# A change to a kernel

A Trainium2 kernel in raw Bass. Each change is traced through the code before it is run; then its result is given, and at the end why.

## The inputs

From the reference program:

~~~python
D_MODEL = 1024
BATCH = 1
SEQ = 1024
DEPTH = 2
N_MEM = 256
EPS = 1e-6
CHUNK = 64
CONV_W = 4
GLA_HEADS = 4
GLA_DK = 64
GLA_DV = 128
GLA_KEY = GLA_HEADS * GLA_DK
GLA_VAL = GLA_HEADS * GLA_DV
GLA_GATE_RANK = 16
GLA_GATE_NORM = 16.0
LRU_WIDTH = D_MODEL // 2
LRU_BLOCKS = 4
LRU_BLOCK = LRU_WIDTH // LRU_BLOCKS
LRU_C = 8.0
AB_IN = 2 * GLA_KEY + 2 * GLA_VAL + GLA_GATE_RANK + 2 * LRU_WIDTH
AB_MIX = GLA_VAL + LRU_WIDTH
GDN_HEADS = 8
GDN_DK = 128
GDN_DV = 128
GDN_KEY = GDN_HEADS * GDN_DK
GDN_VAL = GDN_HEADS * GDN_DV
GDN_CONV_CH = 2 * GDN_KEY + GDN_VAL
GDN_IN = GDN_CONV_CH + GDN_VAL + 2 * GDN_HEADS
XA_HEADS = 4
XA_DH = D_MODEL // XA_HEADS
D_FF = 4 * D_MODEL
N_EVEN = (DEPTH + 1) // 2
N_ODD = DEPTH // 2
kernel_name = "hybrid_gla_rglru_gdn_memxattn_block"
F32 = jnp.float32
~~~

The reference program's inputs, by name, type and shape:

~~~text
x: float32 [1, 1024, 1024]
mem: float32 [1, 256, 1024]
mix_pre_g: float32 [2, 1024]
mix_post_g: float32 [2, 1024]
ab_w_in: float32 [1, 1024, 2576]
gla_gk_w2: float32 [1, 16, 256]
gla_gk_b: float32 [1, 256]
gla_norm_g: float32 [1, 128]
lru_conv_w: float32 [1, 4, 512]
lru_conv_b: float32 [1, 512]
lru_w_a: float32 [1, 4, 128, 128]
lru_b_a: float32 [1, 512]
lru_w_x: float32 [1, 4, 128, 128]
lru_b_x: float32 [1, 512]
lru_lambda: float32 [1, 512]
ab_w_out: float32 [1, 1024, 1024]
gdn_w_in: float32 [1, 1024, 4112]
gdn_conv_w: float32 [1, 4, 3072]
gdn_a_log: float32 [1, 8]
gdn_dt_bias: float32 [1, 8]
gdn_norm_g: float32 [1, 128]
gdn_w_out: float32 [1, 1024, 1024]
xa_pre_g: float32 [2, 1024]
xa_mem_g: float32 [2, 1024]
xa_post_g: float32 [2, 1024]
xa_w_q: float32 [2, 1024, 1024]
xa_w_kv: float32 [2, 1024, 2048]
xa_w_o: float32 [2, 1024, 1024]
mlp_pre_g: float32 [2, 1024]
mlp_post_g: float32 [2, 1024]
mlp_w1: float32 [2, 1024, 4096]
mlp_w2: float32 [2, 4096, 1024]
~~~

## The kernel

This version passes the check below. Parts that the changes do not touch are left out, as marked.

~~~python
from contextlib import ExitStack
import concourse.bass as bass
from concourse import mybir
F32 = mybir.dt.float32
F32R = mybir.dt.float32r
U8 = mybir.dt.uint8
ALU = mybir.AluOpType
ACT = mybir.ActivationFunctionType
AX_X = mybir.AxisListType.X
ds = bass.ds
P = 128
D = 1024
SEQ = 1024
KT = D // P
HALF = 512
N_MEM = 256
CH = 128
NCH = SEQ // CH
LEVELS = 7
EPS = 1e-6
GLA_H, GLA_DK = 4, 64
LRU_T = 4
# ... lines 23 to 27 left out
MLP_G, MLP_T = 8, 4
# ... lines 29 to 34 left out
N_COL = sum(k for _, k in VECTORS)
class Steps:
    AHEAD = 2
    def __init__(self, sem, names):
        self.sem, self.names, self.next = sem, names.split(), 0
    def credit(self, eng):
        self.eng = eng
        eng.sem_inc(self.sem, self.AHEAD * len(self.names))
    def at(self, name, i=0):
        return (i + self.AHEAD) * len(self.names) + (self.names.index(name) + 1)
    def done(self, ins, name, i=None):
        assert self.names[self.next] == name, (self.names[self.next], name)
        self.next = (self.next + 1) % len(self.names)
        ins.then_inc(self.sem, 1)
        if i is not None:
            self.eng.wait_ge(self.sem, self.at(name, i))
class Chain:
    def __init__(self, eng, sem):
        self.eng, self.sem, self.base, self.k = eng, sem, 0, 0
# ... lines 54 to 57 left out
    def loop(self, n, per, body):
        base, self.k = self.base + self.k, 0
        with self.eng.Fori(0, n) as i:
            self.base = i * per + base if per else base
            body(i)
            assert self.k == per, (self.k, per)
        self.base, self.k = base + n * per, 0
def schedule():
    plan, after = {}, []
    unit = 0
# ... lines 68 to 76 left out
    for layer in range(2):
# ... lines 78 to 89 left out
def build(nc, xT, memT, wstream, lru_w, gk_w2, pvec_in, consts_in, masks_in, outT):
    plan, after = schedule()
# ... lines 92 to 94 left out
    with ExitStack() as ctx:
        def place(name, kib, shape, dt):
            return nc.alloc_sbuf_tensor_at(name, shape, dt, offset=base + int(kib * 1024))
        def sem(name):
            return ctx.enter_context(nc.semaphore(name))
# ... lines 100 to 108 left out
        work = place("work", 126, [P, 20, SEQ], F32)
        hid = place("hid", 126 + 8 * 4, [P, MLP_T, 2, SEQ], F32R)
        memhl = place("memhl", 126 + 12 * 4, [P, 2, KT * N_MEM], F32R)
        ps = ctx.enter_context(nc.psum_tensor("ps", [P, 8, HALF], F32))
        qkvz = nc.dram_tensor("qkvz", [4, GDN_H, P, SEQ], F32, kind="Internal").ap()
        ident, ones, tri = consts[:, 0:P], consts[:, P:2 * P], consts[:, 2 * P:3 * P]
        one_col, eps_col = pvec[:, N_COL:N_COL + 1], pvec[:, N_COL + 1:N_COL + 2]
# ... lines 116 to 118 left out
        def unit(t, n=1):
            return flat(work[:, t:t + n, :])
# ... lines 121 to 126 left out
        def part(t, hl):
            return act[:, ds(t, 1), hl, :].rearrange("p a n -> p (a n)")
        def bank(b, n=1):
            return flat(ps[:, b:b + n, :])
        def slot(u):
            return bank(2 * (u % 2), 2)
        def col(name, k=0):
            return pvec[:, ds(k + COL[name], 1)]
        def over(ap, n):
            return ap.unsqueeze(2).to_broadcast([P, ap.shape[1], n])
        def every(ap, n):
            return ap.unsqueeze(1).to_broadcast([P, n, ap.shape[1]])
# ... lines 139 to 146 left out
        act_chain, dve_chain = sem("act_chain"), sem("dve_chain")
# ... lines 148 to 151 left out
        hi_ready, act_ready = sem("hi_ready"), sem("act_ready")
# ... lines 153 to 157 left out
        xpe = Steps(sem("xa_pe"), "S0 T0 S1 V0 T1 V1")
        xact = Steps(sem("xa_act"), "E0 P0 E1 P1")
        xdve = Steps(sem("xa_dve"), "M0 N0 M1 O0 N1 O1")
        mlp_sq, hid_hi, hid_ready = sem("mlp_sq"), sem("hid_hi"), sem("hid_ready")
        mlp_acc = sem("mlp_acc")
        lru_conv, lru_lam, lru_in = sem("lru_conv"), sem("lru_lam"), sem("lru_in")
# ... lines 164 to 170 stand in the diff
        gpe = Steps(sem("gla_pe"), "tr L0 L1 L2 L3 o s")
        o_sq, o_stat, o_rstd, o_n = sem("o_sq"), sem("o_stat"), sem("o_rstd"), sem("o_n")
        conv_done, silu_done = sem("conv_done"), sem("silu_done")
        stored = [sem("stored0"), sem("stored1")]
        loaded = [sem(f"loaded_{k}") for k in "qkvz"]
        ba_t, ba_copy, ba_sig, ba_x, ba_exp, ba_g, ba_cum, ba_done = (
            sem("ba_t"), sem("ba_copy"), sem("ba_sig"), sem("ba_x"), sem("ba_exp"), sem("ba_g"), sem("ba_cum"),
            sem("ba_done"))
        inv = range(LEVELS - 1)
        ppe = Steps(sem("gdn_prep_pe"), "grow kt nrm knt vt g qk z " +
                    " ".join(f"q{n}0 q{n}1 x{n}0 x{n}1" for n in inv))
        fpe = Steps(sem("gdn_fin_pe"), "ks vn o su ot")
        pact = Steps(sem("gdn_prep_act"), "sqk sqq rk eg L LT sc knt z " + " ".join(f"q{n}0 q{n}1" for n in inv))
        fact = Steps(sem("gdn_fin_act"), "vn osq ro hi")
        ppool = Steps(sem("gdn_prep_pool"), "L qg kd")
        pdve = Steps(sem("gdn_prep_dve"), "dg m kn vb mn x0 beg at " + " ".join(f"x{n}0 x{n}1" for n in inv))
        fdve = Steps(sem("gdn_fin_dve"), "r o1 s ss o2 res lo")
        out_done = sem("out_done")
        def in_lin(first, *shape):
            n = 1
            for k in shape:
                n *= k
            names = "abc"[:len(shape)]
            return lin[:, first:first + n].rearrange(f"p ({' '.join(names)}) -> p {' '.join(names)}",
                                                     **dict(zip(names, shape)))
        W2, W4 = 2 * CH, 4 * CH
        gla = {
            "E": [in_lin(j * 9 * W2, 9, 2, CH) for j in range(2)],
            "QZ": [in_lin(18 * W2 + j * W4, 4, CH) for j in range(2)],
            "AT": in_lin(18 * W2 + 2 * W4, 4, CH),
            "ktok": in_lin(18 * W2 + 3 * W4, 2, CH),
            "vtok": in_lin(19 * W2 + 3 * W4, 4, CH),
            "S": in_lin(19 * W2 + 4 * W4, 2, P),
            "VS": [in_lin(20 * W2 + (4 + j) * W4, 4, CH) for j in range(2)],
            "KS": [unit(18)[:, j * W2:(j + 1) * W2].rearrange("p (h n) -> p h n", h=2) for j in range(2)],
            "QS": [unit(18)[:, (2 + j) * W2:(3 + j) * W2].rearrange("p (h n) -> p h n", h=2) for j in range(2)],
            "decay": [small[:, 308 + 2 * j:310 + 2 * j].unsqueeze(2) for j in range(2)],
        }
# ... lines 209 to 214 stand in the diff
            both(NCH - 2, False)
            finish(NCH - 1)
        def chunks(link, prepare, finish, per):
            prepare(0, 0)
            def body(i):
                for j in range(2):
                    prepare(2 * i + (j + 1), 1 - j)
                    finish(2 * i + j, j)
            link.loop(NCH // 2 - 1, per, body)
            prepare(NCH - 1, 1)
            finish(NCH - 2, 0)
            finish(NCH - 1, 1)
        block = ctx.enter_context(nc.Block())
        @block.sync
        def _(sp):
# ... lines 230 to 235 left out
            with sp.Fori(0, NB // 2) as i:
                for j in range(2):
                    sp.wait_ge(w_split, 2 * i + (j + 1))
                    sp.dma_start(wraw[:, j, :], wstream[ds(2 * i + j, 1), :, :].rearrange("b p n -> (b p) n")) \
# ... lines 240 to 245 left out
        def _(pool):
            def split(n, arrived, hi_n, used):
# ... lines 248 to 250 left out
                nc.gpsimd.tensor_tensor(whl[:, j, 0, :], wraw[:, j, :], one_col.to_broadcast([P, D]),
                                        ALU.mult).then_inc(w_hi, 1)
                pool.wait_ge(w_hi, hi_n)
                nc.gpsimd.tensor_tensor(whl[:, j, 1, :], wraw[:, j, :], whl[:, j, 0, :].bitcast(F32),
                                        ALU.subtract).then_inc(w_split, 1)
            def one(n):
                split(n, 16 * (n // 2 + 1), n + 1, (after[n - 2] if n >= 2 else n - 1) + CREDIT)
            def run(n0, cnt):
                one(n0)
                one(n0 + 1)
                with pool.Fori(0, (cnt - 2) // 2) as i:
                    for n in (n0 + 2, n0 + 3):
                        split(n, 16 * i + 16 * (n // 2 + 1), 2 * i + (n + 1), 2 * i + (after[n - 2] + CREDIT))
                for n in range(n0 + cnt // 2 * 2, n0 + cnt):
                    one(n)
            def mlp(n0):
                per = 2 * MLP_T
                for n in range(n0, n0 + per):
                    one(n)
                with pool.Fori(0, MLP_G - 1) as g:
# ... lines 271 to 276 stand in the diff
                pool.wait_ge(fpe.sem, fpe.at("su", p - 1))
                ppool.done(nc.gpsimd.tensor_tensor(unit(18), unit(4), unit(0), ALU.mult), "qg")
                pool.wait_ge(pact.sem, pact.at("sc", p))
                pool.wait_ge(pdve.sem, pdve.at("kn", p))
# ... lines 281 to 291 stand in the diff
                    with pool.Fori(0, NCH) as p:
                        gdn(p)
                run(plan[f"out{layer}"][0], KT)
                run(plan[f"kv{layer}"][0], 2 * KT)
                run(plan[f"xq{layer}"][0], 2 * KT)
                mlp(plan[f"mlp{layer}"][0])
        @block.scalar
        def _(eng):
            A = nc.scalar.activation
            link = Chain(eng, act_chain)
            count = {"square": 0, "hi": 0, "norm": 0}
# ... lines 303 to 308 left out
            def squares_from(src, ready=None):
                n0 = KT * count["square"]
                count["square"] += 1
# ... lines 312 to 316 left out
                link.loop(KT // 2, 0, body)
            def rstd():
                count["norm"] += 1
                eng.wait_ge(stat_done, count["norm"])
                link(A(unit(RSTD), bank(4, 2), ACT.Ln, scale=1.0 / D, bias=eps_col))
                A(unit(RSTD), unit(RSTD), ACT.Exp, scale=-0.5).then_inc(rstd_ready, 1)
            def hi_normed():
# ... lines 324 to 326 left out
                def body(i):
                    for j in range(2):
                        eng.wait_ge(xn_ready, 2 * i + (n0 + j + 1))
                        met()
                        A(part(2 * i + j, 0), unit(SQ + j), ACT.Copy).then_inc(hi_ready, 1)
                link.loop(KT // 2, 0, body)
            def evacuate(u, u_static, out, func=ACT.Copy, **kw):
                eng.wait_ge(unit_done, u + (1 + CREDIT))
                return A(out, slot(u_static), func, **kw).then_inc(evac, 1)
            def out_epilogue(u0):
                n0 = KT * count["square"]
                count["square"] += 1
                def body(i):
                    for j in range(2):
                        eng.wait_ge(unit_done, 2 * i + (u0 + j + 1 + CREDIT))
                        square(slot(u0 + j), n0, i, j)
                        A(tile(work, 2 * i + j), slot(u0 + j), ACT.Copy).then_inc(evac, 1)
                link.loop(KT // 2, 0, body)
            def mem_norm(layer):
# ... lines 346 to 350 left out
                A(small[:, 0:N_MEM], small[:, 0:N_MEM], ACT.Exp, scale=-0.5).then_inc(mem_rstd, 1)
                eng.wait_ge(mem_n, layer + 1)
                A(memhl[:, 0, :], unit(8, 2), ACT.Copy).then_inc(mem_hi, 1)
            def residual_squares_and_kv(layer, h0):
                u0 = plan[f"kv{layer}"][1]
# ... lines 356 to 359 left out
                def body(i):
                    for j in range(2):
                        for k in (2 * j, 2 * j + 1):
                            eng.wait_ge(unit_done, 4 * i + (u0 + k + 1 + CREDIT))
# ... lines 364 to 369 left out
            def attention(layer):
                u0 = plan[f"xq{layer}"][1]
# ... lines 372 to 377 left out
                def body(h):
# ... lines 379 to 382 left out
                    A(vh, v[:, :, ds(h * N_MEM, N_MEM)], ACT.Copy).then_inc(head_ready, 1)
                    for e in range(2):
                        eng.wait_ge(xdve.sem, xdve.at(f"M{e}", k))
# ... lines 386 to 394 left out
            def split_hi(layer):
                count["hi"] += 1
                eng.wait_ge(xdve.sem, xdve.at("O1", XA_H * (layer + 1) - 1))
                def body(i):
                    for j in range(2):
                        A(part(2 * i + j, 0), tile(work, 2 * i + j), ACT.Copy).then_inc(hi_ready, 1)
                link.loop(KT // 2, 0, body)
            def mlp(layer):
                u0 = plan[f"mlp{layer}"][1]
# ... lines 404 to 422 left out
            def mixer0():
                ua, ub = plan["mix0a"][1], plan["mix0b"][1]
                R, I = (lambda t: lin[:, t * SEQ:(t + 1) * SEQ]), (lambda t: lin[:, (4 + t) * SEQ:(5 + t) * SEQ])
                link(A(small[:, 284:288], pvec[:, COL["lru_lambda"]:COL["lru_lambda"] + 4], ACT.Abs))
                A(small[:, 284:288], small[:, 284:288], ACT.Exp, scale=-1.0).then_inc(lam_exp, 1)
# ... lines 428 to 438 left out
                for hp in range(2):
# ... lines 440 to 446 left out
                    A(unit(18), unit(18), ACT.Ln, bias=one_col).then_inc(gk_log, 1)
                eng.wait_ge(lru_conv, LRU_T)
# ... lines 449 to 451 left out
                for t in range(LRU_T):
                    eng.wait_ge(lru_in, t + 1)
                    A(unit(t), R(t), ACT.Exp, scale=small[:, 300 + t:301 + t])
                    A(R(t), R(t), ACT.Tanh, scale=small[:, 304 + t:305 + t]).then_inc(lru_decay, 1)
                for t in range(GLA_H):
                    evacuate(ub + 4 + t, ub + 4 + t, unit(12 + t), ACT.Silu)
                for t in range(LRU_T):
                    eng.wait_ge(lru_gain, t + 1)
                    A(R(t), R(t), ACT.Sqrt).then_inc(lru_root, 1)
                eng.wait_ge(lru_y, LRU_T)
                for t in range(2):
                    evacuate(ub + 8 + t, ub + 8 + t, unit(4 + t), scale=float(GLA_DK) ** -0.5)
# ... lines 464 to 466 left out
                def prepare(c, j):
                    e, vs, ks = gla["E"][j], gla["VS"][j], gla["KS"][j]
                    eng.wait_ge(gpe.sem, gpe.at("L3", c - 2))
                    met()
                    A(vs, work[:, 8:12, ds(c * CH, CH)], ACT.Copy)
                    A(gla["QS"][j], work[:, 4:6, ds(c * CH, CH)], ACT.Copy)
                    gexp.done(A(ks, work[:, 6:8, ds(c * CH, CH)], ACT.Copy), "stage", c)
                    eng.wait_ge(gprep.sem, gprep.at("sub", c))
                    eng.wait_ge(gsel.sem, gsel.at("S", c - 2))
                    A(e[:, 0:8], e[:, 0:8], ACT.Exp)
                    A(e[:, 8], work[:, 16:18, ds(c * CH, CH)], ACT.Exp)
                    gexp.done(A(gla["decay"][j], work[:, 16:18, ds(c * CH + (CH - 1), 1)], ACT.Exp), "exp", c)
                def finish(c, j):
                    eng.wait_ge(gpe.sem, gpe.at("tr", c))
                    A(gla["ktok"], bank(5)[:, 0:2 * P].rearrange("p (h n) -> p h n", h=2), ACT.Copy)
                    gev.done(A(gla["vtok"], bank(4).rearrange("p (h n) -> p h n", h=4), ACT.Copy), "tr", c)
                    eng.wait_ge(gpe.sem, gpe.at("o", c))
# ... lines 484 to 493 stand in the diff
                for h in range(GLA_H):
# ... lines 495 to 501 stand in the diff
                    A(part(LRU_T + h, 0), unit(8 + h), ACT.Copy).then_inc(hi_ready, 1)
                eng.wait_ge(act_ready, 2 * KT)
            def mixer1():
                u0 = plan["mix1"][1]
                eng.sem_inc(stored[0], 16)
                eng.sem_inc(stored[1], 16)
                eng.sem_inc(silu_done, 3)
                def store(kind, h, s):
                    eng.dma_start(qkvz[kind, ds(h, 1), :, :].rearrange("h p n -> (h p) n"),
                                  unit(2 + s)).then_inc(stored[s], 16)
                def body(h):
# ... lines 513 to 518 left out
                    evacuate(4 * h + u0, u0, unit(0))
                    evacuate(4 * h + (u0 + 1), u0 + 1, unit(1))
                    silu(0, 0, 0)
                    evacuate(4 * h + (u0 + 2), u0 + 2, unit(0))
                    silu(1, 1, 0)
                    eng.wait_ge(stored[0], 32 * h + 32)
                    evacuate(4 * h + (u0 + 3), u0 + 3, unit(2), ACT.Silu)
                    eng.wait_ge(evac, 4 * h + (u0 + 4 + CREDIT))
                    store(3, h, 0)
                    silu(2, 1, 1)
                link.loop(GDN_H, 0, body)
                ub = u0 + 4 * GDN_H
                evacuate(ub, ub, unit(7))
                eng.wait_ge(ba_copy, 1)
                beta = small[:, 64:128].rearrange("p (c h) -> p c h", c=NCH)
# ... lines 534 to 545 left out
                def loads(p):
                    eng.wait_ge(pdve.sem, pdve.at("at", p - 1))
# ... lines 548 to 550 left out
                def squares(p):
                    eng.wait_ge(ppe.sem, ppe.at(f"x{LEVELS - 2}1", p - 1))
                    eng.wait_ge(pdve.sem, pdve.at("dg", p))
# ... lines 554 to 563 left out
                def decays(p):
                    eng.wait_ge(pdve.sem, pdve.at("m", p))
# ... lines 566 to 573 left out
                def output_norm(c):
                    eng.wait_ge(fdve.sem, fdve.at("o1", c))
                    eng.wait_ge(fpe.sem, fpe.at("su", c))
                    fact.done(A(unit(16), unit(19), ACT.Square), "osq", c)
                    eng.wait_ge(fdve.sem, fdve.at("ss", c))
# ... lines 579 to 583 left out
                def level(p, n):
# ... lines 585 to 587 left out
                def result_hi(c):
                    eng.wait_ge(fdve.sem, fdve.at("res", c))
                    met()
                    fact.done(A(act[:, :, 0, ds(c * CH, CH)], heads(19), ACT.Copy), "hi", c)
                def prepare(p):
                    for kind in (1, 0, 2):
                        load(kind, p)
                    squares(p)
                    decays(p)
                    first_z(p)
                    for n in inv:
                        level(p, n)
                        if n == 0:
                            loads(p + 1)
# ... lines 602 to 614 left out
                def finish(c):
                    load(3, c)
                    new_values(c)
                    output_norm(c)
                    result_hi(c)
# ... lines 620 to 657 left out
        def _(eng):
# ... lines 659 to 661 left out
            count = {"square": 0, "hi": 0, "norm": 0}
# ... lines 663 to 676 left out
            def wait_rstd():
                count["norm"] += 1
                eng.wait_ge(rstd_ready, count["norm"])
            def residual(gain, k0, squares=True):
# ... lines 681 to 685 left out
                def body(i):
# ... lines 687 to 690 left out
                    for j in range(2):
                        h = tile(hres, 2 * i + j)
                        TT(h, h, tile(work, 2 * i + j), ALU.add).then_inc(h_new, 1)
# ... lines 694 to 697 left out
            def lo_part(t, src, n0, i, j):
                eng.wait_ge(hi_ready, 2 * i + (n0 + j + 1))
                TT(part(t, 1), src, part(t, 0).bitcast(F32), ALU.subtract).then_inc(act_ready, 1)
                eng.wait_ge(act_ready, 2 * i + (n0 + j + 1))
# ... lines 702 to 733 left out
            def mem_norm(layer):
# ... lines 735 to 744 left out
                TT(memhl[:, 1, :], unit(8, 2), memhl[:, 0, :].bitcast(F32), ALU.subtract).then_inc(mem_ready, 1)
# ... lines 746 to 751 left out
            def attention(layer):
# ... lines 753 to 755 left out
                def body(h):
                    k = h + XA_H * layer
                    def maxima(e):
                        eng.wait_ge(xpe.sem, xpe.at(f"S{e}", k))
# ... lines 760 to 762 left out
                    def normalise(e):
                        eng.wait_ge(xact.sem, xact.at(f"E{e}", k))
# ... lines 765 to 785 left out
            def mlp(layer):
                u0 = plan[f"mlp{layer}"][1]
                h0 = MLP_T * MLP_G * layer
                link(V.memset(work[:, 0:8, :], 0.0))
                def body(g):
                    for t in range(MLP_T):
                        eng.wait_ge(evac, U_MLP * g + (u0 + t + 1 + CREDIT))
# ... lines 793 to 797 left out
                    for t in range(2 * MLP_T):
                        eng.wait_ge(evac, U_MLP * g + (u0 + MLP_T + t + 1 + CREDIT))
# ... lines 800 to 802 left out
            def mixer0():
                ua = plan["mix0a"][1]
                R, I = (lambda t: lin[:, t * SEQ:(t + 1) * SEQ]), (lambda t: lin[:, (4 + t) * SEQ:(5 + t) * SEQ])
# ... lines 806 to 812 left out
                for t in range(LRU_T):
# ... lines 814 to 816 left out
                for t in range(LRU_T):
                    eng.wait_ge(evac, ua + 9 + 2 * t + 2 + CREDIT)
                    TT(I(t), I(t), unit(t), ALU.mult).then_inc(lru_in, 1)
                for hp in range(2):
# ... lines 821 to 826 left out
                    def scan(c):
                        b = gk[:, ds(c * CH, CH)]
                        V.tensor_tensor_scan(b, ones, b, 0.0, ALU.mult, ALU.add).then_inc(gk_cum, 1)
                    link.loop(NCH, 0, scan)
                for t in range(LRU_T):
# ... lines 832 to 836 left out
                for t in range(LRU_T):
                    eng.wait_ge(lru_root, t + 1)
                    link(TT(I(t), I(t), R(t), ALU.mult))
                    link(V.tensor_tensor_scan(R(t), unit(t), I(t), 0.0, ALU.mult, ALU.add))
                    TT(unit(t), R(t), unit(4 + t), ALU.mult).then_inc(lru_y, 1)
                eng.wait_ge(lru_y, LRU_T)
                for buf in (*gla["QZ"], gla["AT"], gla["S"]):
# ... lines 844 to 856 stand in the diff
                        e_lo, e_up = halves(e[:, level], level)
                        ref = b_lo[:, :, :, b_lo.shape[3] - 1:b_lo.shape[3]].to_broadcast(list(b_lo.shape))
# ... lines 859 to 877 stand in the diff
                        met()
                        for lv in range(2):
                            mask = masks[:, 2 * pair + lv, :].unsqueeze(1).unsqueeze(1).to_broadcast([P, 2, 2, CH])
                            data = ps[:, 2 * (pair % 2):2 * (pair % 2) + 2, lv * W2:(lv + 1) * W2] \
                                .rearrange("p a (b n) -> p a b n", b=2)
                            gsel.done(V.copy_predicated(at4, mask, data), f"L{pair}" if lv else f"m{pair}", c)
                            if not lv:
                                met()
                    eng.wait_ge(gpe.sem, gpe.at("s", c))
                    eng.wait_ge(gsel.sem, gsel.at("S", c - 1))
                    for hp in range(2):
                        s = gla["S"][:, hp, :]
                        last = STT(out=s, in0=s, scalar=gla["decay"][j][:, hp, :], in1=bank(7)[:, hp * P:(hp + 1) * P],
# ... lines 891 to 901 stand in the diff
                    link(STT(out=o, in0=o, scalar=col("gla_norm_g"), in1=unit(4 + h), op0=ALU.mult, op1=ALU.mult))
                    TT(o, o, unit(12 + h), ALU.mult).then_inc(o_n, 1)
                for h in range(GLA_H):
                    eng.wait_ge(hi_ready, n0 + LRU_T + h + 1)
                    TT(part(LRU_T + h, 1), unit(8 + h), part(LRU_T + h, 0).bitcast(F32), ALU.subtract) \
                        .then_inc(act_ready, 1)
            def mixer1():
                u0 = plan["mix1"][1]
                def body(h):
                    for k in range(3):
                        eng.wait_ge(evac, 4 * h + (u0 + k + 1 + CREDIT))
# ... lines 913 to 915 left out
                link.loop(GDN_H, 9, body)
                t6 = unit(6)
                def grid(first, n=8):
                    return t6[:, first:first + NCH * n].rearrange("p (c k) -> p c k", c=NCH)
# ... lines 920 to 923 left out
                TT(grid(128), grid(0, 16)[:, :, 8:16], every(dt, NCH), ALU.add).then_inc(ba_x, 1)
# ... lines 925 to 928 left out
                link(TT(grid(320), grid(320), every(t6[:, 256:264], NCH), ALU.mult))
# ... lines 930 to 937 left out
                g, L, LT, S = heads(4), heads(5), heads(6), heads(15)
                X, Z = heads(12), heads(13)
# ... lines 940 to 994 left out
                def level(p, n):
# ... lines 996 to 1014 left out
                def prepare(p):
                    start(p)
                    identity(p)
                    differences(p)
                    keys(p)
                    values_(p)
                    matrix(p)
                    decayed(p)
                    scores(p)
                    for n in inv:
                        level(p, n)
                def both(c, more):
# ... lines 1027 to 1039 left out
                    for n in inv:
                        level(p, n)
# ... lines 1042 to 1045 left out
                def finish(c):
                    link(V.tensor_copy(gs["egs"], gs["egl"]))
                    link(TS(gs["rqs"], gs["rkq"][:, 8:16], float(P) ** -0.5, None, ALU.mult))
                    rhs(c)
                    output_state(c)
                    output_squares(c)
                    output_scaled(c)
                    result(c)
                    result_lo(c)
                for name in ("egl", "rkq"):
                    link(V.memset(gs[name], 0.0))
                gdn_chunks(link, prepare, finish, both, 6)
            for s in (xdve, gprep, gsel, pdve, fdve):
                s.credit(eng)
            eng.sem_inc(sq_used, CREDIT)
            eng.sem_inc(mlp_acc, MLP_T)
            eng.wait_ge(const_in, 48)
            link(V.tensor_copy(masks[:], unit(14, 2).rearrange("p (m n) -> p m n", n=P)))
            sum_squares()
            eng.wait_ge(x_in, 16)
            normed("mix_pre_g", 0)
# ... lines 1067 to 1088 left out
        def _(eng):
            mm, tr = nc.tensor.matmul, nc.tensor.transpose
            link = Chain(eng, None)
            count = {"square": 0, "act": 0}
            def gemm(n, n_static, u, u_static, rhs=None, kts=KT, first=0, fresh=None, width=HALF, done=True):
                w = n_static % 2
                eng.wait_ge(w_split, n + (1 + CREDIT))
                eng.wait_ge(evac, u + 1)
                out = slot(u_static)
                halves = 2 if width == HALF else 1
                rhs = rhs or (lambda kt, hl, k: act[:, kt, hl, k * HALF:(k + 1) * HALF])
                for kt in range(kts):
                    if fresh:
                        eng.wait_ge(fresh[0], fresh[1] + (kt + 1))
                    for wp, xp in ((0, 0), (0, 1), (1, 0)):
                        for k in range(halves):
                            at = first + kt * P
# ... lines 1106 to 1118 stand in the diff
                        gemm(2 * i + (n0 + j), n0 + j, 2 * i + (u0 + j), u0 + j, **kw)
                link.loop(cnt // 2, 0, body)
                if cnt % 2:
                    gemm(n0 + cnt - 1, n0 + cnt - 1, u0 + cnt - 1, u0 + cnt - 1, **kw)
            def stats():
                count["square"] += 1
                eng.wait_ge(sq_used, KT * count["square"] + CREDIT)
                for k in range(2):
                    last = mm(bank(4 + k), ones, unit(SSQ)[:, k * HALF:(k + 1) * HALF], start=True, stop=True)
                last.then_inc(stat_done, 1)
            def mem_stat_():
                eng.wait_ge(mem_ssq, count.setdefault("mem", 0) + 1)
                count["mem"] += 1
                mm(bank(7)[:, 0:N_MEM], ones, small[:, 0:N_MEM], start=True, stop=True).then_inc(mem_stat, 1)
# ... lines 1133 to 1145 left out
            def attention(layer):
                n0, u0 = plan[f"xq{layer}"]
                q, kk = work[:, 10:12, :], unit(8, 2).rearrange("p (t m) -> p t m", m=N_MEM)
# ... lines 1149 to 1154 left out
                def head(h, more):
# ... lines 1156 to 1163 left out
                    def p_transposes(e):
                        eng.wait_ge(xdve.sem, xdve.at(f"N{e}", k))
                        eng.wait_ge(xdve.sem, xdve.at("O0", k) if e else xdve.at("O1", k - 1))
# ... lines 1167 to 1193 left out
            def mlp(layer):
                n0, u0 = plan[f"mlp{layer}"]
# ... lines 1196 to 1198 left out
                def body(g):
                    for b in range(MLP_T):
                        gemm(per * g + (n0 + b), n0 + b, U_MLP * g + (u0 + b), u0 + b, fresh=None if b else ready)
                    for b in range(MLP_T):
                        for o in range(2):
                            n, u = n0 + MLP_T + b, u0 + MLP_T + 2 * b + o
                            gemm(per * g + n, n, U_MLP * g + u, u, kts=MLP_T, first=o * MLP_T * P,
                                 rhs=lambda kt, hl, k: hid[:, kt, hl, k * HALF:(k + 1) * HALF],
                                 fresh=None if b or o else (hid_ready, MLP_T * g + MLP_T * MLP_G * layer))
                link.loop(MLP_G, 0, body)
            def mixer0():
                ua = plan["mix0a"][1]
                project("mix0a", 9)
                eng.wait_ge(lruw_in, 32)
                for t in range(LRU_T):
                    eng.wait_ge(lru_conv, t + 1)
                    for k in range(2):
# ... lines 1216 to 1218 left out
                        for half in range(2):
                            at = slice(half * HALF, (half + 1) * HALF)
                            last = mm(slot(u)[:, at], w, unit(t)[:, at], start=True, stop=True)
                        last.then_inc(unit_done, 1)
                for hp in range(2):
                    u = ua + 9 + 2 * LRU_T + hp
                    eng.wait_ge(evac, u + 1)
                    for half in range(2):
                        at = slice(half * HALF, (half + 1) * HALF)
                        last = mm(slot(u)[:, at], small[0:16, hp * P:(hp + 1) * P], unit(11)[0:16, at], start=True,
                                  stop=True)
                    last.then_inc(unit_done, 1)
# ... lines 1231 to 1237 stand in the diff
                    gpe.done(transposes(bank(5)[:, 0:W2].rearrange("p (h n) -> p h n", h=2), e[:, 7], 2), "tr")
                    for pair in range(4):
                        if pair < 2:
                            eng.wait_ge(gsel.sem, gsel.at(f"L{pair + 2}", c - 1))
                        else:
                            eng.wait_ge(gsel.sem, gsel.at(f"L{pair - 2}", c))
                        for lv in range(2):
                            level = 2 * pair + lv
                            for h in range(GLA_H):
                                par, hp = h % 2, h // 2
                                rows = slice(64 * par, 64 * par + 64)
                                lhs = e[rows, level, hp, :] if level < DIAG else ks[rows, hp, :]
                                rhs = e[rows, level, hp, :] if level < DIAG else q[rows, hp, :]
                                at = lv * W2 + hp * CH
                                last = mm(ps[:, 2 * (pair % 2) + par, at:at + CH], lhs, rhs, start=True, stop=True)
                        gpe.done(last, f"L{pair}")
                    eng.wait_ge(gev.sem, gev.at("tr", c))
                    eng.wait_ge(gsel.sem, gsel.at("S", c - 1))
                    eng.wait_ge(gsel.sem, gsel.at("L3", c))
                    for h in range(GLA_H):
                        par, hp = h % 2, h // 2
                        o = bank(6)[:, h * CH:(h + 1) * CH]
                        mm(o, gla["S"][:, hp, :], gla["QZ"][j][:, h, :], start=True, stop=False)
                        last = mm(o, gla["vtok"][:, h, :], gla["AT"][:, 2 * par + hp, :], start=False, stop=True)
                    gpe.done(last, "o")
                    for h in range(GLA_H):
                        par, hp = h % 2, h // 2
                        last = mm(ps[64 * par:64 * par + 64, 7, hp * P:(hp + 1) * P],
                                  gla["ktok"][:, hp, 64 * par:64 * par + 64], gla["vtok"][:, h, :], start=True,
                                  stop=True)
                    gpe.done(last, "s")
                def body(i):
# ... lines 1270 to 1282 stand in the diff
                ub = plan["mix1"][1] + 4 * GDN_H
                eng.wait_ge(evac, ub + 1 + CREDIT)
                transposes(heads_of(bank(4, 2)), heads(7), NCH).then_inc(ba_t, 1)
                eng.wait_ge(ba_g, 1)
                mm(bank(6)[:, 0:64], tri, unit(6)[:, 512:576], start=True, stop=True).then_inc(ba_cum, 1)
                def on(steps, name, i):
                    eng.wait_ge(steps.sem, steps.at(name, i))
                def each(first_bank, lhs, rhs, hs=range(GDN_H), start=True, stop=True):
                    for h in hs:
                        last = mm(bank(first_bank + (h // 4 - hs[0] // 4))[:, (h % 4) * P:(h % 4 + 1) * P],
                                  lhs[:, h, :], rhs[:, h, :], start=start, stop=stop)
                    return last
                KN, KNT, R, M, AT, X, Z, Q, S, VN, KD, QG = (heads(t) for t in (7, 8, 9, 10, 11, 12, 13, 14, 15, 16,
                                                                             17, 18))
                def start(p):
                    on(pdve, "dg", p)
                    for k in range(2):
                        last = mm(bank(k), ones, unit(4)[:, k * HALF:(k + 1) * HALF], start=True, stop=True)
# ... lines 1301 to 1304 left out
                    for k, t in enumerate((7, 14)):
                        for h in range(GDN_H):
                            last = mm(bank(4)[:, 8 * k + h:8 * k + h + 1], heads(t)[:, h, :], ones[:, 0:1], start=True,
                                      stop=True)
                    ppe.done(last, "nrm")
                def state_keys(c):
                    on(fdve, "s", c - 1)
                    on(pdve, f"x{LEVELS - 2}1", c)
                    fpe.done(each(6, KNT, S), "ks")
# ... lines 1314 to 1345 left out
                def inverse(p):
                    for n in inv:
# ... lines 1348 to 1353 left out
                        for k in range(2):
                            hs = range(4 * k, 4 * k + 4)
                            on(pact, f"q{n}{k}", p)
                            if n == 0 and k == 0:
                                on(pdve, "at", p)
                            if n < LEVELS - 2:
                                each(4 + k, Q, X, hs)
                            ppe.done(each(6 + k, X, Q, hs), f"x{n}{k}")
                def prepare(p):
                    start(p)
                    keys_values(p)
                    matrices(p, None)
                    inverse(p)
# ... lines 1367 to 1375 left out
                def finish(c):
                    state_keys(c)
                    new_values(c)
                    output_state(c)
                    output_transposes(c)
                gdn_chunks(link, prepare, finish, both, 0)
            eng.sem_inc(unit_done, CREDIT)
            for s in (xpe, gpe, ppe, fpe):
                s.credit(eng)
            eng.wait_ge(const_in, 48)
            stats()
            mixer0()
            for layer in range(2):
                if layer:
# ... lines 1390 to 1399 stand in the diff
                        rhs=lambda kt, hl, k: memhl[:, hl, kt * N_MEM:(kt + 1) * N_MEM])
                stats()
                value_transposes(layer, count["square"])
                attention(layer)
                project(f"xo{layer}", KT)
# ... lines 1405 to 1408 left out
def host_arrays(x):
    import numpy as np
    def block(w):
        full = np.zeros((D, P), w.dtype)
        full[:, :w.shape[1]] = w
        return full.reshape(KT, P, P).transpose(1, 0, 2).reshape(P, D)
    def blocks(w):
        return [block(w[:, n:n + P]) for n in range(0, w.shape[1], P)]
# ... lines 1417 to 1423 left out
    for layer in range(2):
# ... lines 1425 to 1434 left out
        for g in range(MLP_G):
            rows = slice(g * MLP_T * P, (g + 1) * MLP_T * P)
            stream += blocks(w1[:, rows])
            part = w2[rows].reshape(MLP_T, P, KT // 2, 2, P).transpose(2, 1, 3, 0, 4)
# ... lines 1439 to 1448 left out
    for level in range(LEVELS):
        half = P >> (level + 1)
# ... lines 1451 to 1471 left out
~~~

## The check

Each version is built for the chip and then run in the instruction-level simulator with its race detector on. The run must end, and the outputs must be finite and agree with the reference within bounds. A version can fail by a data race, a semaphore race, a deadlock, NaN or inf, wrong values, a read of memory that it has not written, or a refusal by the build. The simulator fills memory that was never written with NaN and refuses most reads of bytes that still belong to an earlier tile. The race detector takes semaphore waits and drains, with what follows from them, as order. Queue order serves between TensorE's matmuls and transposes, except in the row-tile case below; on another engine it does not order a compute instruction's write after an earlier compute instruction's read, whatever the distance. It also counts as data races, when nothing orders them, two engines on one PSUM bank and 32-partition quadrant, reads included; two matmuls from different row tiles of one tiling mode into one bank and quadrant; and two Pool instructions in which different Q7 cores both read or both write the same 16 partitions, the cores being counted from each operand's start partition. A wait on an engine's compute instruction covers its earlier compute instructions. Most reads of SBUF or PSUM bytes last written under another tensor's name are refused, padding included.

## Change 1, to the kernel above

~~~diff
--- before.py
+++ after.py
@@ -164,7 +164,8 @@
         lam_exp, lru_decay, lru_gain, lru_root, lru_y = (sem("lam_exp"), sem("lru_decay"), sem("lru_gain"),
                                                          sem("lru_root"), sem("lru_y"))
         gk_log, gk_part, gk_cum = sem("gk_log"), sem("gk_part"), sem("gk_cum")
-        gprep = Steps(sem("gla_prep"), "sub E")
+        gprep = Steps(sem("gla_prep"), "sub")
+        gpool = Steps(sem("gla_pool"), "E")
         gsel = Steps(sem("gla_select"), "m0 L0 m1 L1 m2 L2 m3 L3 S")
         gexp = Steps(sem("gla_exp"), "stage exp")
         gev = Steps(sem("gla_evac"), "tr o")
@@ -209,6 +210,10 @@
         gs = {name: small[:, 128 + 8 * k:128 + 8 * k + n] for name, k, n in
               (("rkq", 0, 16), ("dec", 2, 8), ("gd", 3, 8), ("egl", 4, 8), ("gl", 5, 8), ("egt", 6, 8), ("g", 7, 8),
                ("ro", 8, 8), ("oss", 9, 8), ("nb", 10, 8), ("bt", 11, 8), ("beg", 12, 8), ("rqs", 13, 8), ("egs", 14, 8))}
+        def halves(ap, level):
+            half = CH >> (level + 1)
+            v = ap.rearrange("p h (n s t) -> p h n s t", s=2, t=half)
+            return v[:, :, :, 0, :], v[:, :, :, 1, :]
         def gdn_chunks(link, prepare, finish, both, per):
             prepare(0)
             link.loop(NCH - 2, per, lambda c: both(c, True))
@@ -271,6 +276,16 @@
                     for n in range(n0 + per, n0 + 2 * per):
                         split(n, 8 * per * g + 16 * (n // 2 + 1), per * g + (n + 1),
                               U_MLP * g + (after[n - 2] + CREDIT))
+            def gla_decayed(c, j):
+                mul = nc.gpsimd.tensor_tensor
+                e = gla["E"][j]
+                q, k = (work[:, t:t + 2, ds(c * CH, CH)] for t in (4, 6))
+                pool.wait_ge(gexp.sem, gexp.at("exp", c))
+                for level in range(LEVELS):
+                    e_lo, e_up = halves(e[:, level], level)
+                    mul(e_lo, e_lo, halves(k, level)[0], ALU.mult)
+                    mul(e_up, e_up, halves(q, level)[1], ALU.mult)
+                gpool.done(mul(e[:, 7], e[:, 7], k, ALU.mult), "E")
             def gdn(p):
                 pool.wait_ge(pact.sem, pact.at("L", p))
                 ppool.done(nc.gpsimd.tensor_tensor(heads(5), heads(5), over(gs["nb"], CH), ALU.mult), "L")
@@ -281,11 +296,15 @@
                 ppool.done(nc.gpsimd.tensor_tensor(heads(17), heads(7), over(gs["dec"], P), ALU.mult), "kd")
             pool.sem_inc(w_split, CREDIT)
             ppool.credit(pool)
+            gpool.credit(pool)
             nc.gpsimd.memset(one_col, 1.0).then_inc(cols_set, 1)
             nc.gpsimd.memset(eps_col, EPS).then_inc(cols_set, 1)
             pool.wait_ge(cols_set, 2)
             run(plan["mix0a"][0], 9)
             run(plan["mix0b"][0], 12)
+            with pool.Fori(0, NCH // 2) as i:
+                for j in range(2):
+                    gla_decayed(2 * i + j, j)
             for layer in range(2):
                 if layer:
                     run(plan["mix1"][0], 4 * GDN_H + 1)
@@ -484,10 +503,10 @@
                     met()
                     gev.done(A(work[:, 8:12, ds(c * CH, CH)], bank(6).rearrange("p (h n) -> p h n", h=4), ACT.Copy),
                              "o", c)
-                chunks(link, prepare, finish, 0)
                 count["hi"] += 1
                 for t in range(LRU_T):
                     A(part(t, 0), unit(t), ACT.Copy).then_inc(hi_ready, 1)
+                chunks(link, prepare, finish, 0)
                 eng.wait_ge(gsel.sem, gsel.at("S", NCH - 1))
                 eng.dma_start(hres[:], xT).then_inc(x_in, 16)
                 eng.wait_ge(gev.sem, gev.at("o", NCH - 1))
@@ -495,7 +514,8 @@
                     A(unit(4 + h), unit(8 + h), ACT.Square).then_inc(o_sq, 1)
                 for h in range(GLA_H):
                     eng.wait_ge(o_stat, h + 1)
-                    link(A(unit(4 + h), slot(h), ACT.Ln, scale=1.0 / P, bias=eps_col))
+                    link(A(unit(4 + h), bank(2 * h, 2), ACT.Ln, scale=1.0 / P, bias=eps_col))
+                for h in range(GLA_H):
                     A(unit(4 + h), unit(4 + h), ACT.Exp, scale=-0.5).then_inc(o_rstd, 1)
                 for h in range(GLA_H):
                     eng.wait_ge(o_n, h + 1)
@@ -844,13 +864,13 @@
                     link(V.memset(buf, 0.0))
                 eng.wait_ge(gk_cum, 2 * NCH)
                 eng.wait_ge(evac, plan["mix0b"][1] + 12 + CREDIT)
-                def halves(ap, level):
-                    half = CH >> (level + 1)
-                    v = ap.rearrange("p h (n s t) -> p h n s t", s=2, t=half)
-                    return v[:, :, :, 0, :], v[:, :, :, 1, :]
+                n0 = KT * count["hi"]
+                count["hi"] += 1
+                for t in range(LRU_T):
+                    eng.wait_ge(hi_ready, n0 + t + 1)
+                    TT(part(t, 1), unit(t), part(t, 0).bitcast(F32), ALU.subtract).then_inc(act_ready, 1)
                 def prepare(c, j):
-                    e, qz = gla["E"][j], gla["QZ"][j]
-                    q, k, b = (work[:, t:t + 2, ds(c * CH, CH)] for t in (4, 6, 16))
+                    e, b = gla["E"][j], work[:, 16:18, ds(c * CH, CH)]
                     eng.wait_ge(gpe.sem, gpe.at("o", c - 2))
                     for level in range(LEVELS):
                         b_lo, b_up = halves(b, level)
@@ -859,19 +879,13 @@
                         TT(e_lo, ref, b_lo, ALU.subtract)
                         TT(e_up, b_up, ref, ALU.subtract)
                     gprep.done(TT(e[:, 7], b[:, :, CH - 1:CH].to_broadcast([P, 2, CH]), b, ALU.subtract), "sub", c)
+                def finish(c, j):
+                    at4 = gla["AT"].rearrange("p (a b) n -> p a b n", a=2)
+                    qz = gla["QZ"][j].rearrange("p (h r) n -> p h r n", r=2)
                     eng.wait_ge(gexp.sem, gexp.at("exp", c))
-                    for level in range(LEVELS):
-                        e_lo, e_up = halves(e[:, level], level)
-                        TT(e_lo, e_lo, halves(k, level)[0], ALU.mult)
-                        TT(e_up, e_up, halves(q, level)[1], ALU.mult)
-                    TT(e[:, 7], e[:, 7], k, ALU.mult)
                     for par in range(2):
                         rows = slice(64 * par, 64 * par + 64)
-                        out = qz.rearrange("p (h r) n -> p h r n", r=2)[rows, :, par, :]
-                        last = TT(out, e[rows, 8], q[rows], ALU.mult)
-                    gprep.done(last, "E", c)
-                def finish(c, j):
-                    at4 = gla["AT"].rearrange("p (a b) n -> p a b n", a=2)
+                        TT(qz[rows, :, par, :], gla["E"][j][rows, 8], work[rows, 4:6, ds(c * CH, CH)], ALU.mult)
                     eng.wait_ge(gpe.sem, gpe.at("o", c - 1))
                     for pair in range(4):
                         eng.wait_ge(gpe.sem, gpe.at(f"L{pair}", c))
@@ -891,11 +905,6 @@
                                    op0=ALU.mult, op1=ALU.add)
                     gsel.done(last, "S", c)
                 chunks(link, prepare, finish, 0)
-                n0 = KT * count["hi"]
-                count["hi"] += 1
-                for t in range(LRU_T):
-                    eng.wait_ge(hi_ready, n0 + t + 1)
-                    TT(part(t, 1), unit(t), part(t, 0).bitcast(F32), ALU.subtract).then_inc(act_ready, 1)
                 for h in range(GLA_H):
                     eng.wait_ge(o_rstd, h + 1)
                     o = unit(8 + h)
@@ -1106,13 +1115,20 @@
                             last = mm(out[:, k * HALF:k * HALF + width], whl[:, w, wp, at:at + P], rhs(kt, xp, k),
                                       start=kt == wp == xp == 0, stop=kt == kts - 1 and wp == 1)
                 last.then_inc(unit_done, 1)
-            def project(name, cnt, fresh=True, **kw):
+            def project(name, cnt, fresh=True, between=None, **kw):
                 n0, u0 = plan[name]
+                if between and not fresh:
+                    gemm(n0, n0, u0, u0, **kw)
+                    gemm(n0 + 1, n0 + 1, u0 + 1, u0 + 1, **kw)
+                    between()
+                    n0, u0, cnt = n0 + 2, u0 + 2, cnt - 2
                 if fresh:
                     ready = (act_ready, KT * count["act"])
                     count["act"] += 1
                     gemm(n0, n0, u0, u0, fresh=ready, **kw)
                     gemm(n0 + 1, n0 + 1, u0 + 1, u0 + 1, **kw)
+                    if between:
+                        between()
                     n0, u0, cnt = n0 + 2, u0 + 2, cnt - 2
                 def body(i):
                     for j in range(2):
@@ -1231,7 +1247,7 @@
                 project("mix0b", 12, fresh=False)
                 def chunk(c, j):
                     e, ks, q = gla["E"][j], gla["KS"][j], gla["QS"][j]
-                    eng.wait_ge(gprep.sem, gprep.at("E", c))
+                    eng.wait_ge(gpool.sem, gpool.at("E", c))
                     eng.wait_ge(gexp.sem, gexp.at("stage", c))
                     eng.wait_ge(gev.sem, gev.at("tr", c - 1))
                     transposes(bank(4).rearrange("p (h n) -> p h n", h=4), gla["VS"][j], 4)
@@ -1270,13 +1286,12 @@
                     for j in range(2):
                         chunk(2 * i + j, j)
                 link.loop(NCH // 2, 0, body)
+                eng.wait_ge(gsel.sem, gsel.at("S", NCH - 1))
                 for h in range(GLA_H):
                     eng.wait_ge(o_sq, h + 1)
-                    if h >= 2:
-                        eng.wait_ge(o_rstd, h - 1)
                     for half in range(2):
                         at = slice(half * HALF, (half + 1) * HALF)
-                        last = mm(slot(h)[:, at], ones, unit(4 + h)[:, at], start=True, stop=True)
+                        last = mm(bank(2 * h, 2)[:, at], ones, unit(4 + h)[:, at], start=True, stop=True)
                     last.then_inc(o_stat, 1)
             def mixer1():
                 project("mix1", 4 * GDN_H + 1)
@@ -1390,10 +1405,9 @@
                     stats()
                     stats()
                     mixer1()
-                mem_stat_()
                 if layer:
                     eng.wait_ge(fdve.sem, fdve.at("lo", NCH - 1))
-                project(f"out{layer}", KT, fresh=not layer)
+                project(f"out{layer}", KT, fresh=not layer, between=mem_stat_)
                 stats()
                 eng.wait_ge(mem_ready, layer + 1)
                 project(f"kv{layer}", 2 * KT, fresh=False, width=N_MEM,
~~~

### Trace

1. The diff, hunk by hunk.
 - `gprep` keeps only "sub"; a new semaphore `gla_pool` carries `gpool` "E".
 - `halves` moves to builder scope.
 - Pool gains `gla_decayed`, which multiplies `gla["E"][j]` by k and q from `work[:, 4:8]`. It also gains a credit and a loop of 4 x 2 chunks between the `mix0b` and `out0` weight splits.
 - ACT: the LRU `part(t, 0)` copies go before `chunks`. The Ln reads `bank(2 * h, 2)`, all Ln before all Exp.
 - DVE: the LRU `part(t, 1)` subtractions go before `chunks`. QZ moves from `prepare` to `finish`, and the E multiplications leave.
 - PE: `project` gets `between`; `chunk` waits on `gpool`; o_stat sums go to banks 0-7 with one wait on gsel S, and the `o_rstd` wait goes; `mem_stat_` moves from before `project("out…")` to after its second gemm.

2. Step counts. `gprep` has one name, so its credit is 2 and `at("sub", c)` = c + 3. `gpool` is the same: chunk 0 waits for 3, chunk 7 for 10; credit 2 plus 8 increments is 10. ACT's "sub" wait uses the same object. For c - 2 = -2, `gpe.at("o", -2)` = 6, below the credit of 14. Counts agree.

3. Pool operands. `mul(e_lo, e_lo, halves(k, level)[0], ALU.mult)` has SBUF operands starting at partition 0, with three free dimensions. Core k stays on its own 16 partitions in every operand. The levels and halves are disjoint, so no Pool instruction reads what another Pool instruction wrote. GpSimd elementwise mult on SBUF is legal.

4. Is E ordered? DVE writes the differences and signals sub c. ACT waits for that, exponentiates and signals exp c. Pool waits for exp c, and PE waits for `gpool.at("E", c)`. For reuse, DVE's `prepare` at c = 2 waits for `gpe.at("o", 0)`, which follows PE's wait on Pool's E 0. ACT's rewrite of `e[:, 8]` waits for `gsel.at("S", c - 2)`, after DVE's QZ reads. This closes for c = 2, 4 and 7.

5. QZ now follows exp c inside `finish`. PE's o reads `gla["QZ"][j]` after `gsel.at("L3", c)`, a later DVE instruction, and a wait covers the earlier ones. The overwrite two chunks on was preceded on DVE by the wait for o of c - 2. The operands of each half start at the same partition, 0 or 64. Closed.

6. Deadlock among the chunks? ACT runs prepare(1) before finish(0), and needs only sub 1, which DVE gives before its own finish(0). Pool's chunk 0 needs exp 0 alone. PE's o 0 needs tr 0 from ACT, then L3 0. At c = 7 the tail repeats this. Pool reaches its loop after splitting the mix0b blocks, which PE consumes before its chunks; `out0` blocks are needed only afterwards. No cycle.

7. Hoisted LRU parts. Could they overwrite `act` while mix0b gemms read it? DVE's subtractions follow `eng.wait_ge(evac, plan["mix0b"][1] + 12 + CREDIT)`, so mix0b is finished for them. ACT's copies follow its evacuations; the lines for the last two units (464 to 466) are left out. ACT has waited for `lru_y`, so units 0-3 hold the result. `hi_ready` order is unchanged. One consequence remains: `act_ready` reaches KT + 4 = 12 before the first chunk.

8. The o_stat sums. h = 0..3 go to banks 0-1, 2-3, 4-5, 6-7. The gsel S wait puts DVE's reads of banks 0-3 and 7 before them. Banks 4, 5 and 6 were read by ACT before its Square that increments `o_sq`. These writes are in order. The Ln of h overwrites `unit(4 + h)` after o_stat h + 1, so PE has read it.

9. What follows on PE after the h = 3 sum? It now goes straight to `project("out0", ..., between=mem_stat_)`. With `fresh` set, the first gemm waits for
 - `w_split`, which Pool raises;
 - `evac` at u + 1;
 - `act_ready` at 8 + 1 for kt = 0, up to 12 for kt = 3.
 Question: does any of these follow ACT's Ln reads of banks 0-3?

10. Unit numbers: mix0a has 9, the LRU gates 8, and the two gate products are `ua + 9 + 2 * LRU_T + hp`. With mix0b placed next this gives mix0b 19 to 30 and out0 starting at 31. The schedule lines are left out, but the parity matters little, since gemm 0 and gemm 1 together use both slots: banks 2-3 and 0-1. ACT reads `bank(0, 2)` for h = 0 and `bank(2, 2)` for h = 1.

11. Test each wait.
 - `act_ready` 9 to 12 were met before the chunks (step 7), so they say nothing about Ln. Only 13, at kt = 4, follows `o_n`, and so `o_rstd` and all four Ln. By then kt = 0..3 have written both banks of the slot.
 - `evac` is raised by evacuations of units; the Ln only takes `link`, and the Exp only `o_rstd`. The last evacuations of mix0b precede the chunks.
 - `w_split` comes from Pool, whose out0 blocks depend on the wstream DMA, gexp and unit counts, none of them after Ln.
 - PE's last earlier wait is `o_sq` 4, raised by the fourth Square. On ACT every Ln comes after that Square.
 So nothing orders gemm 0's first write after ACT's read of the same banks.

12. What ordered this before? `mem_stat_()` stood ahead of `project`, and its `eng.wait_ge(mem_ssq, ...)` held PE. The producer of `mem_ssq` is in left-out lines, but the old `act_ready` was also raised for LRU parts before any `o_rstd` wait, so that wait is the only printed candidate. The change places it after the second gemm, too late for either. The removed `if h >= 2: eng.wait_ge(o_rstd, h - 1)` would have covered Ln 0 and 1, and it is gone as well.

13. Could gemm 1 be safe? It follows gemm 0's kt = 4 to 7 waits, which follow `o_n`, so its slot is ordered after all Ln. The fault is gemm 0's slot: banks 2-3 against Ln h = 1 under the count of step 10, or banks 0-1 against Ln h = 0 with the other parity. Either pair meets on all four quadrants.

14. `mem_stat_` itself writes bank 7 after gemm 0's kt = 7 wait, which follows the Ln of `bank(6, 2)`; ordered. The first two gemms need only earlier evacuations, so ACT's memory norm does not close a cycle. Layer 1 waits for fdve lo before its gemms. Neither fails.

15. The Trainium skill's PSUM page says engines must be guarded by bank and quadrant with semaphores; two engines meeting there raise a collision rather than stall. ACT's Ln and PE's gemm 0 share a bank with no wait between them. Even if the sums for h = 2 and 3 usually give Ln time to finish, the detector takes only waits, with what follows from them, as order between these two engines. The other paths close, so the forecast is a data race on PSUM at the start of out0.

Verdict before the run: it fails with a data race (chance of passing: 6 in 100).

### Result

The version failed with a data race.

~~~text
PsumBankConflict: PSUM bank conflict (core 0): Activation READ(ps) and the earlier PE WRITE(ps) both use PSUM bank 2, partitions 0-31, and nothing orders them: the earlier instruction is PE instruction #1449 and engine Activation is only synchronized with PE instructions through #1434.
Prior Instruction I-6736 :  PE Matmult out=[dt.float32@ps_set+1024:[[4096, 128], [1, 512]]] in=[dt.float32r@act_51_set+2048:[[16384, 128], [1, 512]], dt.float32r@whl_53_set+3200:[[4096, 128], [1, 128]]] start_tensor_calc=False stop_tensor_calc=False tile_size=(128, 128) tile_position=(0, 0) 
Current Instruction I-1355 : ACT Activation wait:S[o_stat]>=2 out=[dt.float32@work_58_set+5120:[[20480, 128], [1, 1024]]] in=[dt.float32@ps_set+1024:[[4096, 128], [1, 1024]], dt.float32@pvec_56_set+261:[[262, 128], [1, 1]], 0.0078125, 0] func=ActivationFunctionType.Ln  update:S[act_chain]++1
~~~

## Trying a fix

Steps 11 and 13 found this: ACT's `o_stat>=2` Ln (h = 1) reads from bank 2, and PE #1449, whose operand offsets give kt = 1, is the 11th matmul of out0's gemm 0, four sum matmuls past #1434. PE needs a wait covering all four Ln.

~~~diff
--- before.py
+++ after.py
@@ -1294,4 +1294,5 @@
                         last = mm(bank(2 * h, 2)[:, at], ones, unit(4 + h)[:, at], start=True, stop=True)
                     last.then_inc(o_stat, 1)
+                eng.wait_ge(o_rstd, GLA_H)
             def mixer1():
                 project("mix1", 4 * GDN_H + 1)
~~~

All four Ln precede the Exps that raise `o_rstd`, so count 4 orders every sum-bank read before gemm 0. ACT gets there with `o_stat` 4, which PE raises before the new wait, so no cycle forms, and four is exactly the number of increments. The remaining risk is a second fault in the moved `mem_stat_`, the memory norm or the later layer, where several lines are left out. Chance of passing: 87 in 100.

The patched version passed the check.

The run confirms that the wait `eng.wait_ge(o_rstd, GLA_H)` cures the race and hides no second fault that the check sees; the patched version was not run on a chip. "PE needs a wait covering all four Ln" is too strong: gemm 0 needs only Ln h = 1, and `act_ready` 13 orders the rest before gemm 1. Count 1 would already follow every Ln. Given up is the overlap of gemm 0's kt = 0 to 3 with Ln and Exp.

## Why change 1 failed

A matmul group may start in a bank only when its first write there is ordered, by a wait or what follows from one, after the last access of another engine to the same bank and quadrants; here that access is ACT's Ln read. The check's rule on one bank and quadrant asks for this. Before the change, the LRU parts did not wait for Ln either, and the `o_rstd` waits covered only Ln 0 and 1; the likely protection was `mem_stat_()`'s `mem_ssq` wait ahead of `project`, whose producer is left out. The Trainium skill's PSUM page says the hardware does not arbitrate, so a chip run can be harmed when the timing overlaps (not run).

The trace in hindsight. The forecast was right, and step 11 decided it: `act_ready` 9 to 12 precede Ln, and only 13 follows it. Step 10's bank count rested on left-out schedule lines; the message settles it. Step 12 is false where it says the removed wait "would have covered Ln 0 and 1": with all Ln before all Exp, `o_rstd` 1 follows Ln 3, so PE at h = 2 would wait for ever. The patched version avoids that by waiting on `o_rstd` after the last sum. Step 12's reading of `mem_ssq` is a guess about left-out lines. Step 14 is inexact where it says that the first two gemms "need only earlier evacuations": gemm 0 also waits for `act_ready` 13 to 16, on which step 13 rests. The recounts in steps 2, 7 and 13 hold. The trace named no second fault, and the run showed none.

To carry over. When a change moves a PSUM reader's banks or drops a wait between a reader and the next matmul group, list every wait on that engine ahead of the group's first write to the bank, earlier ones included, and check that one follows the read. A readiness counter orders the read only if the increment that is waited for follows the read.
